# A change to a kernel

A Trainium2 kernel in raw Bass. Each change is traced through the code before it is run; then its result is given, and at the end why.

## The inputs

From the reference program:

~~~python
D_MODEL = 1024
BATCH = 1
SEQ = 256
DEPTH = 4
GRID_W = 64
CTX_LEN = 256
N_MIXERS = 3
EPS = 1e-6
NEG_INF = -1e30
ROPE_BASE = 10000.0
ADA_STD = 0.02
A_HEADS = 16
A_KV_HEADS = 4
A_HEAD_DIM = 64
A_WINDOW = 128
A_BLOCK = 128
A_WIDTH = A_HEADS * A_HEAD_DIM
A_KV_WIDTH = A_KV_HEADS * A_HEAD_DIM
A_IN = 2 * A_WIDTH + 2 * A_KV_WIDTH
B_HEADS = 8
B_NOPE = 128
B_ROPE = 64
B_VDIM = 128
B_Q_RANK = 256
B_KV_RANK = 128
B_BLOCK = 128
B_WIDTH = B_HEADS * B_VDIM
B_IN = B_Q_RANK + B_KV_RANK + B_ROPE + B_WIDTH
C_HEADS = 4
C_QK_DIM = 128
C_V_DIM = 256
C_QK_WIDTH = C_HEADS * C_QK_DIM
C_WIDTH = C_HEADS * C_V_DIM
C_CONV = 5
C_CHUNK = 128
C_IN = 2 * C_QK_WIDTH + 3 * C_WIDTH + 4 * C_HEADS
F_BIAS = 3.0
DEPTH_2 = 1
HEAD_DIM = 64
NSA_HEADS = 8
NSA_KV_GROUPS = 2
SWA_HEADS = 8
SWA_KV_GROUPS = 2
FOX_HEADS = 8
MIX_WIDTH = 8 * HEAD_DIM
N_BRANCH = 3
Q_BLOCK = 128
CMP_LEN = 32
CMP_STRIDE = 16
CMP_HIDDEN = 256
SLC_LEN = 64
SLC_TOPK = 8
NSA_WINDOW = 256
SWA_WINDOW = 128
def setup_inputs(seed=0):
    out = dict(first_inputs(seed))
    for name, value in second_inputs(seed + 1).items():
        if name != "x":
            out[name + "_2"] = value
    return out
def setup_inputs(seed=0):
    import zlib
    import numpy as np
    out = dict(_drawn_inputs(seed))
    spreads = {}
    factors = {'l0_sink': 8.0,
     'l1_g_qa': 3.462,
     'l3_sink': 8.0,
     'norm_mix_2': 3.319,
     'qk_gain_2': 5.247,
     'cmp_pos_2': 4.487,
     'sinks_2': 22.164,
     'conv_b_2': 6.197,
     'norm_ffn_2': 4.503}
    for name, (base, spread) in spreads.items():
        noise = np.random.default_rng([zlib.crc32(name.encode()), seed]).standard_normal(out[name].shape)
        drawn = base * np.exp(spread * noise) if base else spread * noise
        out[name] = jnp.asarray(drawn.astype(out[name].dtype))
    for name, factor in factors.items():
        out[name] = (out[name] * factor).astype(out[name].dtype)
    return out
~~~

## The kernel

This version passes the check below. Parts that the changes do not touch are left out, as marked.

~~~python
import math
from contextlib import ExitStack
import numpy as np
import concourse.bass as bass
from concourse import mybir
from concourse.alu_op_type import AluOpType as ALU
ACT = mybir.ActivationFunctionType
AX = mybir.AxisListType
F32 = mybir.dt.float32
F32R = mybir.dt.float32r
BF16 = mybir.dt.bfloat16
D = 1024
EPS = 1e-6
NEG = -1e30
LAT, CTX = (0, 1), (2, 3)
def _blocks(cols, ks):
    def lay(w):
        out = []
        for c in cols:
            wc = w[:, c]
            wc = wc.reshape(w.shape[0] // (128 * ks), ks, 128, len(c)).transpose(0, 2, 1, 3)
            out.append(wc.reshape(wc.shape[0], 128, ks * len(c)))
# ... lines 23 to 34 left out
def _split(cols, n):
    return [cols[i:i + n] for i in range(0, len(cols), n)]
def _gate_columns(w):
    out = np.zeros((w.shape[0], 128), w.dtype)
    for q, src in enumerate((4096, 4104, 4100, 4108)):
        out[:, 32 * q:32 * q + 4] = w[:, src:src + 4]
    return out
def _weights():
    w = {}
    pp = _pair_perm()
    def add(name, src, cols, ks, rows, pick=None):
        lay = _blocks(cols, ks)
        nb = len(cols) * rows // (128 * ks)
        w[name] = (src, (lambda a, lay=lay, pick=pick: lay(pick(a) if pick else a)), nb, ks * len(cols[0]))
# ... lines 49 to 82 left out
    for name in ("gate", "up"):
        add(f"f_{name}", f"w_{name}_2", _split(_r(0, 2816), 128), 8, D, pick=lay0)
# ... lines 85 to 169 left out
    for k, (src, n) in COLS.items():
# ... lines 171 to 188 left out
class Queue:
    def __init__(self, sem):
        self.sem, self.n, self.ops, self.seen = sem, 0, [], {}
    def wait(self, *toks):
        for t in toks:
            if t is None:
                continue
            if isinstance(t, list):
                self.wait(*t)
                continue
            sem, v = t
            if self.seen.get(id(sem), 0) < v:
                self.seen[id(sem)] = v
                self.ops.append(lambda e, sem=sem, v=v: e.wait_ge(sem, v))
    def run(self, fn, *toks):
        self.wait(*toks)
        self.ops.append(fn)
    def do(self, fn, *toks):
        self.wait(*toks)
        self.n += 1
        self.ops.append(lambda e: fn(e).then_inc(self.sem, 1))
        return (self.sem, self.n)
    def now(self):
        return (self.sem, self.n)
    def replay(self, e):
        for op in self.ops:
            op(e)
class Vec(Queue):
# ... lines 217 to 226 left out
    def rmax(self, out, a, *w):
        return self.do(lambda e: e.reduce_max(out, a, AX.X), *w)
# ... lines 229 to 232 left out
class Act(Queue):
# ... lines 234 to 241 left out
class Pe(Queue):
    def mm(self, out, lhsT, rhs, start, stop, *w, sig=False):
        fn = lambda e: e.matmul(out, lhsT, rhs, start=start, stop=stop)
        return self.do(fn, *w) if sig else self.run(fn, *w)
    def tr(self, out, a, ident, *w, sig=False):
        fn = lambda e: e.transpose(out, a, ident)
        return self.do(fn, *w) if sig else self.run(fn, *w)
class Banks:
    def __init__(self, ps):
        self.ps, self.held, self.last = ps, [False] * 8, [[] for _ in range(8)]
        self.given, self.n = [0] * 8, 0
    def take(self, pool):
        free = [b for b in pool if not self.held[b]]
        assert free, f"no bank free in {pool}"
        b = min(free, key=lambda b: self.given[b])
        self.held[b] = True
        return b
    def give(self, b, *toks):
        assert self.held[b]
        self.n += 1
        self.held[b], self.last[b], self.given[b] = False, list(toks), self.n
class Block:
    pass
class Stream:
    def __init__(self, n):
        self.n, self.order, self.split_n = n, [], 0
        self.raw, self.h, self.l, self.sem, self.others = [], [], [], [], []
        for i in range(NR):
            at = n.here(8 * SLOT)
            self.raw.append(n.at(f"w_raw{i}", [128, SLOT], F32, at))
            self.l.append(n.at(f"w_l{i}", [128, SLOT], F32R, at))
            self.h.append(n.at(f"w_h{i}", [128, SLOT], F32R, at + 4 * SLOT))
            self.sem.append(n.sem(f"w_dma{i}"))
        self.sem_h, self.sem_l = n.sem("w_rounded"), n.sem("w_rest")
        self.rounded = self.done = 0
    def loaded(self, j):
        return (self.sem[j % NR], 16 * (j // NR + 1))
    def next(self, name, i, ks, cols, raw=False, ahead=AHEAD):
        b = Block()
        b.j, b.name, b.i, b.words = len(self.order), name, i, ks * cols
        b.is_raw, b.free = raw, None
        s = b.j % NR
        b.nsplit = self.split_n
        if not raw:
            self.split_n += 1
        self.order.append(b)
        view = lambda t: t[:, 0:ks * cols].rearrange("p (k n) -> p k n", k=ks)
        b.raw, b.h, b.l = view(self.raw[s]), view(self.h[s]), view(self.l[s])
        if raw:
            b.ready = [self.loaded(b.j)]
        else:
            b.ready = [(self.sem_h, b.nsplit + 1), (self.sem_l, b.nsplit + 1)]
        self.split_to(b.j + ahead, b.j + max(ahead - 1, 0))
# ... lines 295 to 306 stand in the diff
            self.rounded += 1
        while self.done <= rest:
            self.n.V.ops.append(lambda e, j=self.done: self.rest(e, j))
            self.done += 1
    def round(self, e, j):
        if j < len(self.order) and not self.order[j].is_raw:
            b = self.order[j]
            s, w = j % NR, b.words
            e.wait_ge(*self.loaded(j))
            e.activation(self.h[s][:, 0:w], self.raw[s][:, 0:w], ACT.Copy).then_inc(self.sem_h, 1)
    def rest(self, e, j):
        if j < len(self.order) and not self.order[j].is_raw:
            b = self.order[j]
            s, w = j % NR, b.words
            e.wait_ge(self.sem_h, b.nsplit + 1)
            e.tensor_tensor(self.l[s][:, 0:w], self.raw[s][:, 0:w], self.h[s][:, 0:w].bitcast(F32),
                            ALU.subtract).then_inc(self.sem_l, 1)
    def after(self, fn, toks):
        q = Queue(None)
        q.run(fn, *toks)
        self.others.append((len(self.order) + NR - 1, q))
    def load(self, e):
        for b in self.order:
            while self.others and self.others[0][0] < b.j:
                self.others.pop(0)[1].replay(e)
            if b.j >= NR:
                e.wait_ge(*self.order[b.j - NR].free)
            src = self.n.w[b.name][b.i]
            e.dma_start(self.raw[b.j % NR][:, 0:b.words], src).then_inc(self.sem[b.j % NR], 16)
        for _, q in self.others:
            q.replay(e)
class Net:
    def __init__(self, nc, ctx, dram):
        self.nc, self.ctx, self.dram = nc, ctx, dram
        self.w = dram["w"]
        self.pos = (nc.sbuf_base + 31) // 32 * 32
        self.P, self.V, self.A, self.G = (k(self.sem(s)) for k, s in
                                          ((Pe, "pe"), (Vec, "dve"), (Act, "act"), (Vec, "pool")))
        self.S = Queue(self.sem("sp"))
        ps = ctx.enter_context(nc.psum_tensor("ps", [128, 8, 512], F32))
        self.ps = ps
        self.B = Banks(ps)
        self.dma_n = 0
        self.dense = DENSE
    def sem(self, name):
        return self.ctx.enter_context(self.nc.semaphore(name))
    def here(self, nbytes):
        p = self.pos
        self.pos += (nbytes + 31) // 32 * 32
        return p
    def at(self, name, shape, dt, off):
        return self.nc.alloc_sbuf_tensor_at(name, shape, dt, offset=off)
    def new(self, name, shape, dt=F32):
        return self.at(name, shape, dt, self.here(4 * int(np.prod(shape[1:]))))
# ... lines 361 to 369 stand in the diff
        q.run(lambda e: e.dma_start(out, src).then_inc(sem, 16), *toks)
        return (sem, 16)
    def fence(self):
        return [q.now() for q in (self.P, self.V, self.A, self.G)]
def drain(gen):
    for _ in gen:
        pass
def weave(main, other, num, den):
    owed = 0
    for _ in main:
        owed += num
        while owed >= den:
            owed -= den
            next(other, None)
    drain(other)
def braid(*gens):
    gens = list(gens)
    while gens:
        for g in gens[:]:
            if next(g, braid) is braid:
                gens.remove(g)
            else:
                yield
def paced(gen, k):
    for i, _ in enumerate(gen):
        if i % k == k - 1:
            yield
def chain(*gens):
    for g in gens:
        yield from g
DENSE = (0, 1, 2, 3)
PAIR = (0, 1)
TRANS = (4, 5)
ATT = (6, 7)
def dense_tok(n, name, first, nk, ks, cols, hT, groups, evac):
    nq = nk // ks
    held = []
    for group in groups:
        only, final = len(groups) == 1, group is groups[-1]
        bank = {}
        for q in range(nq):
            if group is groups[0]:
                held.append(n.W.next(name, first + q, ks, cols, ahead=AHEAD if only else min(AHEAD, NR - 1 - q)))
            c = held[q]
            for t in group:
# ... lines 415 to 417 left out
                out = n.bank(b, cols)
                last = final and t == group[-1]
                for s in range(ks):
                    k = q * ks + s
                    hh, hl = hT.h[:, k, t * 128:t * 128 + 128], hT.l[:, k, t * 128:t * 128 + 128]
                    n.P.mm(out, hh, c.h[:, s], k == 0, False, c.ready, hT.tok[k, t], n.B.last[b] if k == 0 else None)
                    n.P.mm(out, hh, c.l[:, s], False, False)
                    end = k == nk - 1
                    tok = n.P.mm(out, hl, c.h[:, s], False, end, sig=(s == ks - 1 and (last or end)))
                if last:
                    c.free = tok
                if q == nq - 1:
                    if last and not only:
                        n.W.split_to(held[0].j + NR, held[0].j + NR)
                    evac(t, b, tok)
                if t != group[-1]:
                    yield False
            if final and not only and q:
                n.W.split_to(held[0].j + NR - 2 + q, held[0].j + NR - 3 + q)
            yield q == nq - 1
def singles(tiles):
    return [(t,) for t in tiles]
def dense_ch(n, name, first, count, ks, cols, hT, t0, ntok, evac):
    for i in range(count):
        c = n.W.next(name, first + i, ks, cols)
        for g in range(cols // 128):
            b = n.B.take(n.dense)
            out = n.bank(b, ntok)
            for k in range(ks):
                wh, wl = c.h[:, k, g * 128:g * 128 + 128], c.l[:, k, g * 128:g * 128 + 128]
                hh, hl = hT.h[:, k, t0:t0 + ntok], hT.l[:, k, t0:t0 + ntok]
                tk = [hT.tok[k, t] for t in range(t0 // 128, (t0 + ntok) // 128)]
                n.P.mm(out, wh, hh, k == 0, False, c.ready, tk, n.B.last[b] if k == 0 else None)
                n.P.mm(out, wh, hl, False, False)
                tok = n.P.mm(out, wl, hh, False, k == ks - 1, sig=(k == ks - 1))
                if (k + 1) * ntok % 1024 == 0 and k < ks - 1:
                    yield False
            if g == cols // 128 - 1:
                c.free = tok
            evac(i * (cols // 128) + g, b, tok)
            yield True
class Parts:
    def __init__(self, h, l):
        self.h, self.l, self.tok = h, l, {}
def begin(n):
    n.x_ctx = n.pos + 8 * D
    X = n.new("x", [128, 4, D])
    n.X, n.xtok = X, {}
# ... lines 466 to 472 stand in the diff
    n.identr = n.new("identr", [128, 128], F32R)
    n.maskb = n.at("maskb", [128, 2, 128], BF16, n.here(512))
    n.identb = n.at("identb", [128, 128], BF16, n.here(256))
    n.selr = n.new("selr", [128, 2], F32R)
    n.phalf = n.new("phalf", [128, 8])
    n.epst = n.new("eps", [128, 1])
    n.st, n.mstat, n.pstat = n.new("st", [128, 128]), n.new("mstat", [128, 8]), n.new("pstat", [128, 16])
    n.cT, n.cu = n.new("cT", [128, 8, 32]), n.new("cu", [128, 2, 8])
    n.stage_at = n.pos
    n.stage = [n.new(f"stage{i}", [128, 512]) for i in range(2)]
    n.stage_tok = [None, None]
    at = n.here(4 * D)
    n.gt_at = at
    n.gt, n.gtl = n.at("gt_rows", [128, D], F32, at), n.at("gt_rest", [128, D], F32R, at)
# ... lines 487 to 497 stand in the diff
    n.ph_tok = n.G.memset(n.phalf[:], -0.5)
    v = n.V.stt(n.cu[:], n.cu[:], 1.0, n.cc[:], ALU.add, ALU.mult, a)
    n.cT_tok = n.V.ts(n.cT[:, :, 0:2].rearrange("p k v -> p v k"), n.cu[:], 0.5, ALU.mult, None, None, v, z)
    n.V.copy(n.identr[:], n.c["ident"], n.ctok)
    n.V.copy(n.identb[:], n.c["ident"])
    n.V.copy(n.selr[:], n.c["selb"])
def ada(n, pool, groups, bc=None, steps=(), lag=2, ahead=AHEAD, places=()):
    late, places = [], list(places)
    def tick():
        for x in late[:]:
            x[0] -= 1
            if x[0] <= 0:
                late.remove(x)
                x[1]()
    for i, b in groups:
        bank = n.B.take(pool)
        for half in range(2):
            for r in range(2):
                x = (2 * b + half) * 2 + r
                c = (n.W.aside(f"l{i}_ada", x, 4, 256, places.pop(0)) if places else
                     n.W.next(f"l{i}_ada", x, 4, 256, raw=True, ahead=ahead))
                for j in range(4):
                    tok = n.P.mm(n.ps[32 * j:32 * j + 32, bank, half * 256:half * 256 + 256], n.cT[:, 4 * r + j, :],
                                 c.raw[:, j], r == 0, r == 1, c.ready, n.cT_tok,
                                 n.B.last[bank] if half + r == 0 else None, sig=(j == 3))
                c.free = tok
                tick()
                yield
        if b < 4:
            s = n.stage_n % 2
            n.stage_n += 1
            v = n.A.copy(n.stage[s][:], n.bank(bank), tok, n.stage_tok[s])
            late.append([lag, lambda i=i, b=b, s=s, v=v: ada_mod(n, i, b, s, v, pool)])
        else:
            v = n.A.copy(n.gt[:, b * 512 - 2048:b * 512 - 1536], n.bank(bank), tok, n.gt_free)
            n.gt_tok.append(v)
        n.B.give(bank, v)
        if b == 5:
            row = n.dram[f"l{i}_b_ada"].unsqueeze(0)[:, 2048:3072]
            n.gt_tok.append(n.dma(n.A, n.gt[2:3, :], row, n.gt_tok))
            late += [[10 + 2 * x, lambda x=x: bc.step(x, pool)] for x in steps]
    while late:
        tick()
        yield
def ada_mod(n, i, b, s, v, pool):
    mod = n.mod[i % 2]
    mb = n.B.take(pool)
    out = n.bank(mb)
    for j in range(4):
        n.stage_tok[s] = n.P.mm(out[:, 2 * j:2 * j + 2], n.stage[s][:, j * 128:j * 128 + 128], n.c["sel"], True, True, v,
                                n.B.last[mb], sig=(j == 3))
    k = slice(2 * b, 2 * b + 2)
    bc = lambda name: n.v[name][:, k].unsqueeze(2).to_broadcast([128, 2, 2])
    pv = out[:, 0:8].rearrange("p (a k v) -> p a k v", a=2, v=2)
    t = n.V.tt(mod[:, 0, k], pv[:, 0], bc(f"l{i}_b_sh"), ALU.add, n.stage_tok[s], n.mod_last.get(i - 2), n.ctok)
    u = n.V.tt(mod[:, 1, k], pv[:, 1], bc(f"l{i}_b_sc"), ALU.add)
    n.B.give(mb, u)
    u = n.V.stt(mod[:, 1, k], mod[:, 1, k], 1.0, bc(f"l{i}_g_pre"), ALU.add, ALU.mult, u)
    n.mod_ready[i, b] = [t, u]
class Gate:
    def __init__(self, n, i, G, gpost, gth, free):
        self.n, self.G, self.gpost, self.gth, self.free = n, G, gpost, gth, free
        self.post = n.dma(n.S, gpost[:], n.dram[f"l{i}_g_post"].unsqueeze(0).to_broadcast([128, D]), free)
    def step(self, x, pool):
        n = self.n
        if x == 0:
            self.a = n.A.copy(self.gth[:], n.gt[:], n.gt_tok, self.free)
            self.l = n.V.tt(n.gtl[:], n.gt[:], self.gth[:].bitcast(F32), ALU.subtract, self.a)
            n.gt_tok, n.G_tok = [], []
            return
        lc, b = (x - 1) // 2, (x - 1) % 2
        bank = n.B.take(pool)
        sel = n.selr[:, lc:lc + 1].to_broadcast([128, 128])
        c = slice(b * 512, b * 512 + 512)
        n.P.mm(n.bank(bank), sel, self.gth[:, c], True, False, self.a, n.i_tok, n.B.last[bank])
        n.gt_free = n.P.mm(n.bank(bank), sel, n.gtl[:, c], False, True, self.l, sig=True)
        g = n.V.tt(self.G[lc][:, c], n.bank(bank), self.gpost[:, c], ALU.mult, n.gt_free, self.post, self.free)
        n.G_tok.append(g)
        n.B.give(bank, g)
    def all(self, pool, steps=range(5)):
        for x in steps:
            self.step(x, pool)
            yield
def rstd(n, out, ss, scale, *w):
    k = ss.shape[-1]
    v = n.V.ts(out, ss, scale, ALU.mult, EPS, ALU.add, *w)
    return n.G.tt(out, out, n.phalf[:, 0:k], ALU.pow, v, n.ph_tok)
class Rows:
    def __init__(self, n, hT, xn, hf, free, pool):
        self.n, self.hT, self.xn, self.hf, self.free, self.pool = n, hT, xn, hf, free, pool
        self.hf_tok, self.x = [None] * len(hf), 0
        self.xt, self.read = {}, [None] * len(xn)
    def stats(self, t):
        n, i, stat = self.n, t % len(self.xn), self.n.mstat[:, 2 * t:2 * t + 2]
        a = n.A.f(self.xn[i][:], n.X[:, t, :], ACT.Square, n.xtok[t], self.free, self.read[i], accum=stat[:, 0:1])
        self.xt[t] = rstd(n, stat[:, 1:2], stat[:, 0:1], 1.0 / D, a)
    def scaled(self, t):
        n = self.n
        self.xt[t] = n.V.ts(self.xn[t % len(self.xn)][:], n.X[:, t, :], n.mstat[:, 2 * t + 1:2 * t + 2], ALU.mult, None, None, self.xt[t])
    def norm(self, tiles):
        for t in tiles:
            self.stats(t)
            self.scaled(t)
    def step(self, tiles, kp, scale, bias, ready):
# ... lines 602 to 604 left out
        for s in range(2):
            for a, t in enumerate(tiles):
                k = 2 * kp + s
                tok = n.P.tr(n.bank(b)[:, s * w + a * 128:s * w + a * 128 + 128], self.xn[t % len(self.xn)][:, k * 128:k * 128 + 128],
                             n.c["ident"], self.xt[t], n.ctok, n.B.last[b], sig=(s == 1))
# ... lines 610 to 613 left out
        for s in range(2):
            k = 2 * kp + s
            v = n.A.f(f[:, s * w:s * w + w], n.bank(b)[:, s * w:s * w + w], ACT.Identity, tok, ready,
# ... lines 617 to 626 left out
class Post:
# ... lines 628 to 631 left out
    def evac(self, half):
        n = self.n
        def f(t, b, tok):
# ... lines 635 to 646 left out
            self.sum[t] = lambda: n.V.stt(n.X[:, t, :], self.yg[:, t, :], ss[:, 3:4], n.X[:, t, :], ALU.mult, ALU.add, g, v)
# ... lines 648 to 650 left out
    def add(self, t):
        self.n.xtok[t] = self.sum.pop(t)()
class Soft:
    def __init__(self, n, P, st, fence):
        self.n, self.P, self.st, self.fence = n, P, st, fence
        self.free, self.tok, self.was, self.at = [None] * len(P), {}, {}, {}
# ... lines 657 to 663 left out
        self.at[u] = [b, nh, w, scale, sink, v]
# ... lines 665 to 696 left out
    def cols(self, u, nb, pool, evac):
# ... lines 698 to 706 left out
def staged(n_units, lead, ring, soft, peak, cols, late, lag=1, early=True):
    assert 2 < lead < ring
    then, wait = [], []
    u = 0
    while u < n_units + lead or wait or then:
        last, then = then, []
# ... lines 713 to 716 left out
        if lead <= u < n_units + lead:
            cols(u - lead)
            wait += [(u + lag, f) for f in late]
            del late[:]
        last = [f() for f in last]
# ... lines 722 to 736 left out
def rope(n, src, A, B, t, heads, *w):
# ... lines 738 to 744 left out
    a = n.V.tt(A3, s3, cos, ALU.mult, n.ctok, *w)
# ... lines 746 to 762 left out
        src = n.bank(b).rearrange("p (a t) -> p a t", a=4)
# ... lines 764 to 770 left out
class Gqa:
    def __init__(self, n, i, base, last):
        self.n, self.i, self.last = n, i, last
        self.tiles = LAT if last else LAT + CTX
        self.T = 128 * len(self.tiles)
        kb = (dict(k=0, V=16, q=20, z=36, qs=46, A=54) if last else dict(q=32, k=64, V=80, z=84, qs=100, A=108))
        kb.update(og=114, P=115, PT=123, sink=129, P1=46 if last else 100)
        at = lambda name, shape, dt, k, o=0: n.at(f"l{i}_{name}", shape, dt, base + int((kb[k] + o) * 1024))
# ... lines 779 to 783 left out
        self.A = [at(f"ropeA{x}", [128, 512], F32, "A", 2 * x) for x in range(2)]
# ... lines 785 to 797 left out
    def load(self, fence):
        src = self.n.dram[f"l{self.i}_sink"].unsqueeze(0).to_broadcast([128, 16])
        self.sink_tok = self.n.dma(self.n.A, self.sink[:, 0:16], src, fence)
# ... lines 801 to 808 left out
    def kv(self, hT, fence, groups):
        n = self.n
        def evac(t, b, tok):
# ... lines 812 to 816 left out
            def rows():
# ... lines 818 to 826 left out
                if t in CTX:
# ... lines 828 to 830 left out
            def cols():
                self.qs_free[x], self.ktok[t] = stack_cols(
                    n, self.qs[x], st, lambda j: self.kT[j][:, :, t * 128:t * 128 + 128], TRANS)
            self.later.append([rows, None, None, cols])
# ... lines 835 to 843 left out
    def head_rows(self, t, b, tok, dst, done, fence):
# ... lines 845 to 847 left out
        src, st = [ps, tok], []
# ... lines 849 to 852 left out
        def rows():
            st.extend(stack_rows(n, src[0], src[1], self.qs[x][:], self.qs_free[x], 8))
            if t in CTX:
                n.B.give(b, *st)
            self.tmp[x] = st[1]
        def cols():
            self.qs_free[x], out = stack_cols(n, self.qs[x], st, dst, TRANS)
            done(out)
        self.later.append([rotate, rows, None, cols] if t in LAT else [rows, None, None, cols])
# ... lines 862 to 885 left out
    def units(self, g):
        out = [(g, j, i, [4 * g + j + 2 * a]) for i in LAT for j in range(2) for a in range(2)]
        if not self.last:
            out += [(g, j, t, [4 * g + j, 4 * g + j + 2]) for t in CTX for j in range(2)]
        return out
    def attention(self, groups, P, PT, fence, spool, tpool, opool, lead, lag):
# ... lines 892 to 895 left out
        def peak(u):
# ... lines 897 to 899 left out
            w = [self.qtok[g, t], n.B.last[b], [self.ktok[x] for x in (LAT + CTX if t in LAT else CTX)]]
# ... lines 901 to 916 left out
        def cols(u):
            g, j, t, hs = todo[u]
            x = u % len(PT)
            pt[x] = soft.cols(u, 4, tpool, lambda ps, tok: n.A.copy(PT[x][:], ps, tok, pt_free[x], fence))
            if t in CTX or hs[0] != 4 * g + j:
                late.append(lambda: values(g, j, t, [(u - 1) % len(PT), x] if t in LAT else [x, x]))
        def values(g, j, t, src):
            b = n.B.take(opool)
            for y, c in enumerate(LAT + CTX if t in LAT else CTX):
# ... lines 926 to 934 left out
        yield from staged(len(todo), lead, len(P), soft, peak, cols, late, lag)
# ... lines 936 to 959 left out
class Mla:
    tiles = LAT + CTX
    def __init__(self, n, base):
        self.n = n
        at = lambda name, shape, dt, kb: n.at(f"l1_{name}", shape, dt, base + int(kb * 1024))
# ... lines 965 to 972 left out
        self.A = [at(f"ropeA{x}", [128, 512], F32, 116 + 2 * x) for x in range(2)]
# ... lines 974 to 1078 left out
    def attention(self, fence, spool, tpool, opool):
        n = self.n
        todo = [(h, t) for h in range(8) for t in LAT + CTX]
# ... lines 1082 to 1084 left out
        def peak(u):
# ... lines 1086 to 1089 left out
            s0, ks = slice(t * 128, t * 128 + 128), slice(k0, 512)
            kt = [self.ptok[x] for x in (LAT + CTX if t in LAT else CTX)]
            n.P.mm(ps, self.qn[0][:, h, s0], self.kn[0][:, h, ks], True, False, self.qtok[h], self.ktok[h], n.B.last[b])
            n.P.mm(ps, self.qn[0][:, h, s0], self.kn[1][:, h, ks], False, False)
            n.P.mm(ps, self.qn[1][:, h, s0], self.kn[0][:, h, ks], False, False)
            n.P.mm(ps, self.qr[:, h, s0], self.pe[:, 0, ks], False, False, self.qrtok[t], kt)
            tok = n.P.mm(ps, self.qr[:, h, s0], self.pe[:, 1, ks], False, True, sig=True)
            s_last[h, t] = tok
            soft.peak(u, b, tok, 1, nk, 192.0 ** -0.5)
        def cols(u):
            h, t = todo[u]
            x, nc = u % 2, 4 if t in LAT else 2
            pt[x] = soft.cols(u, nc, tpool, lambda ps, tok: n.A.copy(self.PT[x][:, 0:nc * 128], ps, tok, self.pt_free[x], fence))
            late.append(lambda: values(h, t, x))
        def values(h, t, x):
            b = n.B.take(opool)
            for y, c in enumerate(LAT + CTX if t in LAT else CTX):
# ... lines 1107 to 1111 left out
        yield from staged(len(todo), 3, len(self.Pt), soft, peak, cols, late)
# ... lines 1113 to 1116 left out
class Mlstm:
    ORDER = ((2, 3, 0, 1), (3, 2, 1, 0))
    tiles = LAT + CTX
    KSCALE = 128.0 ** -0.5
    def __init__(self, n, base):
        self.n = n
        at = self.at = lambda name, shape, dt, kb: n.at(f"l2_{name}", shape, dt, base + int(kb * 1024))
        self.qk = at("qk", [128, 8, 512], F32, 32)
        self.va = at("va", [128, 4, 4, 257], F32, 48)
        self.col = at("col", [128, 16, 2, 4], F32, 64.125)
# ... lines 1127 to 1146 left out
        h = {LAT: at("h_lat", [128, 2, 1024], F32, 0), CTX: at("h_ctx", [128, 2, 1024], F32, 40)}
        self.h = {t: h[g][:, t % 2, :] for g in h for t in g}
        self.hf = [at(f"fhf{x}", [128, 512], F32, 101 + 2 * x) for x in range(2)]
        self.pT = {CTX: [at(f"pTc{p}", [128, 8, 256], F32R, 8 + 8 * x) for x, p in enumerate("hl")],
# ... lines 1151 to 1153 left out
    def gates(self, hT, fence):
        n, r, sc = self.n, self.r, self.sc
        V, A = n.V, n.A
        cst = n.dram["cst"]
        tk = {k: n.dma(n.S, r[k][:], cst[0:64, CONST_AT[k][0]:CONST_AT[k][0] + 512], fence) for k in ("scan_mul", "scan_add")}
# ... lines 1159 to 1187 left out
        def maxima():
# ... lines 1189 to 1198 left out
            for d in range(2):
                i = slice(32 * d, 32 * d + 4), slice(64 + 32 * d, 68 + 32 * d)
                V.tt(self.pick[:, 4 * d:4 * d + 4], n.c["ident"][:, i[0]], n.c["ident"][:, i[1]], ALU.add, n.ctok, fence)
            x["M"] = V.tt(self.negMr[64:128], self.negM[:], self.negMr[0:64].bitcast(F32), ALU.subtract, a0)
            x["nm"] = A.f(r["nm"][:], r["nm"][:], ACT.Exp, nm, scale=-1.0)
        def columns():
# ... lines 1205 to 1210 left out
            for k in range(2):
                v = V.copy(self.col[:, 8 * k:8 * k + 8], n.bank(b[k]).rearrange("p (k d h) -> p k d h", d=2, h=32)[:, :, :, 0:4], p, fence)
                n.B.give(b[k], v)
            x["col"] = v
        def last():
# ... lines 1216 to 1223 left out
            self.ctok = [w, V.ts(self.col[:, 4:8], self.col[:, 4:8], 0.5 * self.KSCALE, ALU.mult, None, None, x["col"])]
            self.Mtok = x["M"]
        def evac(g, b, tok):
            ps = n.bank(b)
            bias = n.v["l2_b_gate"]
            x["ig"] = V.ts(r["ig"][:], ps[0:64, :], bias[0:64, 0:1], ALU.add, None, None, tok, n.ctok, fence)
            x["f"] = V.ts(r["lf"][:], ps[64:128, :], bias[0:64, 1:2], ALU.add, None, None, tok, n.ctok, fence)
# ... lines 1231 to 1233 left out
    def qkv(self, hT, fence):
# ... lines 1235 to 1238 left out
        def evac(k, b, tok):
# ... lines 1240 to 1243 left out
            def conv():
                y = self.qk[:, k, :].rearrange("p (s t) -> p s t", s=2)
                v = n.V.ts(y, xp[:, :, 0:256], w[:, 5 * k:5 * k + 1], ALU.mult, None, None, a, n.ctok, fence)
# ... lines 1247 to 1302 left out
    def chunks(self, fence, pool):
        n = self.n
        ctok, dtok = {}, {}
        steps = [(d, c) for c in range(4) for d in range(2)]
        kE = lambda d, c: self.k0[d][:] if c == 0 else self.kt[:, self.ORDER[d][c], :]
        at = {}
# ... lines 1309 to 1318 left out
        def weights(x):
# ... lines 1320 to 1323 left out
            for h in range(4):
                a = n.A.f(D[:, h * 128:h * 128 + 128], n.bank(b)[:, h * 128:h * 128 + 128], ACT.Exp, p, free, self.ctok, fence,
                          bias=self.col[:, t, d, h:h + 1])
            n.B.give(b, a)
            at[x] = a
        def masked(x):
# ... lines 1330 to 1333 left out
            if c < 3:
                e = self.col[:, 4 + t, d, :].unsqueeze(2).to_broadcast([128, 4, 128])
                ke = n.G.tt(kE(d, c).rearrange("p (h s) -> p h s", h=4), self.kt[:, t, :].rearrange("p (h s) -> p h s", h=4),
                            e, ALU.mult, self.kttok[t], self.ctok, fence, n.G.now())
# ... lines 1338 to 1343 left out
        for x, (d, c) in enumerate(steps):
# ... lines 1345 to 1347 left out
            D = lambda h: self.Dt[x][:, h * 128:h * 128 + 128]
# ... lines 1349 to 1356 left out
            if c:
                bd = n.B.take(pool)
                two = n.bank(bd, 8).rearrange("p (h x) -> p h x", x=2)
                for h in range(4):
                    p = n.P.mm(two[:, h], q(h), self.C[:, 4 * d + h, 255:257], True, True, ctok[4 * d + h], n.B.last[bd], sig=True)
            a = self.col[:, 12 + t, d, :]
# ... lines 1363 to 1366 left out
            w = n.V.tt(dn[:, 1], dn[:, 1], self.col[:, 8 + t, d, :], ALU.max, w)
# ... lines 1368 to 1417 left out
            for h, (b, p2) in enumerate(bc):
                r8 = 4 * d + h
                out = n.bank(b, 257)
                if c == 0:
                    ctok[r8] = n.V.copy(self.C[:, r8, :], out, p2, fence)
                else:
                    ctok[r8] = n.V.stt(self.C[:, r8, :], self.C[:, r8, :], self.aend[:, r8, t:t + 1], out, ALU.mult, ALU.add,
                                       p2, p, ctok[r8])
                n.B.give(b, ctok[r8])
# ... lines 1427 to 1478 left out
    def out_parts(self):
        class View:
            def __init__(s, pT, x):
                s.pT, s.x = pT, x
            def __getitem__(s, ix):
                p, k, t = ix
                g = LAT if t.start < 256 else CTX
# ... lines 1486 to 1489 left out
class Units:
# ... lines 1491 to 1498 left out
        self.base, self.at = self.u, {}
# ... lines 1500 to 1549 left out
    def cols(self, d, pool, fence):
# ... lines 1551 to 1569 left out
class Mixers:
    def __init__(self, n, base):
        self.n, self.base = n, base
        at = lambda name, shape, dt, kb: n.at(f"m_{name}", shape, dt, base + int(kb * 1024))
        self.at = at
# ... lines 1575 to 1609 left out
    def tables(self, fence):
# ... lines 1611 to 1615 left out
        cs = lambda k, p=128: n.dram["cst"][0:p, CONST_AT[k][0]:CONST_AT[k][0] + CONST_AT[k][1]]
        g = n.dma(n.S, gb[:].rearrange("p a d -> p (a d)"),
                  n.dram["qk_gain_2"].rearrange("l a d -> l (a d)").to_broadcast([128, 384]), fence)
        s = n.dma(n.S, sm[:, 0:8], n.dram["sinks_2"].to_broadcast([128, 8]))
        self.hm, self.sel4, self.row31 = sm[:, 16:24], sm[:, 24:56], sm[:, 56:57]
        o = CONST_AT["hm"][0]
        self.stok = [n.dma(n.S, sm[:, 16:57], n.dram["cst"][:, o:o + 41])]
        t = [n.dma(n.S, tab[0:32, :], n.dram["rel_bias_2"]), n.V.memset(tab[32:33, :], NEG, fence)]
        o = {k: n.dma(n.S, oh[k][:], cs("oh_nsa" if k == "a" else "oh_swa", 33)) for k in "ab"}
# ... lines 1625 to 1629 left out
        for x, k in ((1, "b"), (0, "a")):
# ... lines 1631 to 1635 left out
            w = n.dma(n.S, scr.rearrange("p h m -> h p m"), vec[:].unsqueeze(1).to_broadcast([8, 128, 384]), v)
            self.diag[k] = bass.AP(tensor=scr.tensor, offset=127, ap=[[8 * 384 - 1, 128], [384, 8], [1, 256]]), w
            yield
    def bias(self, kind, fence):
        src, w = self.diag[kind]
        self.bt_tok[kind] = self.n.dma(self.n.S, self.BT[kind][:], src, w, fence)
    def normed(self, ps, nh, tok, fence, gain=None):
# ... lines 1643 to 1649 left out
        def total():
            s = n.A.f(sq, kn, ACT.Square, a, self.qs_free[x], fence)
            v = n.V.do(lambda e: e.tensor_reduce(st[:, 0:nh], h3(sq), AX.X, ALU.add), s, self.tmp[x])
# ... lines 1653 to 1737 left out
    def proj_cmp(self, fence):
# ... lines 1739 to 1741 left out
        def evac(g, b, tok):
# ... lines 1743 to 1748 left out
            def positions():
                for half in range(2):
                    s8 = src[:, 0:16:2, half:half + 15]
                    pos = n.v["cmp_pos"][:, 16 * w + 8 * half:16 * w + 8 * half + 8].unsqueeze(2).to_broadcast([128, 8, 15])
                    self.x_tok.append(n.V.tt(self.Xc[:, w, 8 * half:8 * half + 8, 16 * gg:16 * gg + 15], s8, pos, ALU.add, a, z, n.ctok))
            self.later.append([None, positions])
        yield from self.dense(dense_ch(n, "m_cmp", 0, 4, 8, 128, self.hT, 0, 256, evac))
    def forget(self, fence):
        n = self.n
        V, A = n.V, n.A
# ... lines 1759 to 1762 left out
        at = lambda name, kb: n.at(f"m_{name}", [8, 256], F32, self.base + int(kb * 1024))
        f, e1, one, c = at("f", 117), at("fe", 118), at("fone", 119), at("fc", 120)
        o = V.memset(one[:], 1.0, fence)
        v = V.ts(f[:], n.ps[0:8, b, 0:256], n.v["forget"][0:8], ALU.add, None, None, p, n.ctok, fence)
# ... lines 1767 to 1778 left out
        self.c_read = n.dma(n.S, scr, f[:], ng)
        self.cbc_tok = n.dma(n.S, self.cbc[:].rearrange("p h t -> p (h t)"),
# ... lines 1781 to 1791 left out
    def compress(self, fence, pool):
        n = self.n
        w2s = n.dram["cmp_w2_2"].rearrange("l w (c p) d -> p (l w) c d", p=128)
        w2t = n.dma(n.S, self.w2[:], w2s, fence)
        b = n.B.take(pool)
        for w in range(2):
            for r in range(4):
                c = n.W.next(f"cmp_w1{w}", r, 4, 256, raw=True)
                for j in range(4):
                    tok = n.P.mm(n.ps[32 * j:32 * j + 32, b, w * 256:w * 256 + 256], self.Xc[:, w, 4 * r + j, :], c.raw[:, j],
                                 r == 0, r == 3, c.ready, self.x_tok, n.B.last[b], sig=(j == 3))
# ... lines 1803 to 1877 left out
        v = n.V.do(lambda e: e.tensor_reduce(sm, L2, AX.X, ALU.add), a)
# ... lines 1879 to 1897 left out
    def attend(self, kind, spool, tpool, opool, fence, lead):
# ... lines 1899 to 1927 left out
        def cols(u):
            U.cols(done[u], tpool, fence)
# ... lines 1930 to 1951 left out
        yield from staged(len(todo), lead, U.NP, U, peak, cols, late, 1, False)
# ... lines 1953 to 1987 left out
def add_rows(n, half):
    def evac(t, b, tok):
        sl = slice(half * 512, half * 512 + 512)
        v = n.V.tt(n.X[:, t, sl], n.bank(b), n.X[:, t, sl], ALU.add, tok, n.xtok[t])
        n.B.give(b, v)
        n.xtok[t] = [v] if half == 0 else [n.xtok[t], v]
    return evac
def plain_rows(n, name, base, kb, tmp, hf, f):
    at = lambda nm, shape, dt, k: n.at(f"{name}_{nm}", shape, dt, base + int(k * 1024))
# ... lines 1997 to 2001 left out
    r.at = lambda tiles, kp: r.step(tiles, kp, lambda k: g[:, k:k + 1], lambda k: 0.0, n.ctok)
    return r
def last_out(n, name, x, evac, rows):
    drain(dense_tok(n, name, 0, 8, 2, 512, x, [LAT], evac(0)))
    half = dense_tok(n, name, 4, 8, 2, 512, x, singles(LAT), evac(1))
    tiles(half, 1)
    n.W.split_to(len(n.W.order) + 1, len(n.W.order) + 1)
    rows.norm((0,))
    return half
def second_mix(n, base, m, rows, half, post):
    m.hT = rows.hT
    post.hold = 1
    drain(half)
    f = [[w for _, w in m.diag.values()]]
    first = m.proj_q("c", f, singles(LAT))
# ... lines 2017 to 2019 left out
    rows.norm((1,))
    drain(upto(first, 1))
# ... lines 2022 to 2025 left out
    m.stok.append(n.dma(n.S, m.causal[:], n.dram["cst"][:, CONST_AT["causal"][0]:CONST_AT["causal"][0] + 256], f))
    drain(upto(first, 3))
    rows.at((1,), 0)
    for kp in range(1, 4):
        rows.at((1,), kp)
        drain(upto(first, 1))
    drain(first)
    f = [f, n.fence()]
    drain(m.proj_bkv(f))
# ... lines 2035 to 2053 left out
    drain(m.branch("a", f))
# ... lines 2055 to 2058 left out
    drain(upto(half, 2))
    for kp in range(4):
        rows.at((0,), kp)
    drain(half)
    rows.norm((1,))
    return rows
def second_ffn(n, base, rows):
# ... lines 2066 to 2069 left out
    at = lambda nm, shape, dt, k: n.at(f"f_{nm}", shape, dt, base + int(k * 1024))
# ... lines 2071 to 2082 left out
    def conv(k):
        i = k % 4
        v = n.V.ts(y[i][:], xp[i][:, 0:256], w[:, 3 * k:3 * k + 1], ALU.mult, cb[:, k:k + 1], ALU.add, y_tok[k], y_free[i], n.ctok, f)
# ... lines 2086 to 2101 left out
    for k in range(23):
        if k < 22:
            drain(dense_ch(n, "f_gate", k, 1, 8, 128, hT, 0, 256, lambda g, b, tok: padded(k, b, tok)))
        if k:
            gated(k - 1)
        if k < 22:
            drain(dense_ch(n, "f_up", k, 1, 8, 128, hT, 0, 256, lambda g, b, tok: up.update({k: (b, tok)})))
# ... lines 2109 to 2111 left out
    for half in range(2):
        drain(dense_tok(n, "f_down", 11 * half, 22, 2, 512, ff, [LAT], add_rows(n, half)))
def upto(gen, steps):
    for _ in range(steps):
        next(gen, None)
        yield
# ... lines 2118 to 2121 left out
def rows_of(n, i, base, kb, tmp, free, nx=2, hf=None):
    at = lambda name, shape, dt, k: n.at(f"l{i}_{name}", shape, dt, base + int(k * 1024))
    hT = Parts(at("hTh", [128, 8, 512], F32R, kb), at("hTl", [128, 8, 512], F32R, kb + 16))
    hf = tmp + 4 * nx if hf is None else hf
    r = Rows(n, hT, [at(f"xn{x}", [128, D], F32, tmp + 4 * x) for x in range(nx)],
             [at(f"hf{x}", [128, 512], F32, hf + 2 * x) for x in range(2)], free, TRANS)
    mod = n.mod[i % 2]
    def step(tiles, kp):
        lc = tiles[0] // 2
        r.step(tiles, kp, lambda k: mod[:, 1, k, lc:lc + 1], lambda k: mod[:, 0, k, lc:lc + 1], n.mod_ready[i, kp])
        n.mod_last[i] = n.mod_read
    r.at = step
    return r
def ends(n, i, base, kb, ntiles, at_kb=None):
    at = lambda name, shape, dt, k: n.at(f"l{i}_{name}", shape, dt, base + int(k * 1024))
    g0, g1, gpost, gth, junk, yg = at_kb or (kb, kb + 4, kb + 8, kb + 12, kb + 12, kb + 16)
    G = [at(f"G{x}", [128, D], F32, k) for x, k in enumerate((g0, g1))]
    gpost, gth = at("gpost", [128, D], F32, gpost), at("gth", [128, D], F32R, gth)
    junk, yg = [at(f"junk{x}", [128, 512], F32, junk + 2 * x) for x in range(2)], at("yg", [128, ntiles, D], F32, yg)
    return (G, gpost, gth), Post(n, G, yg, junk, n.pstat)
def turn(n, i, og, post, rows, order=(LAT, CTX), beside=None):
    first, second = order
    half = dense_tok(n, f"l{i}_out", 0, 8, 2, 512, og, singles(first + second), post.evac(0))
    if beside:
        weave(beside, upto(half, 8), 8, 14)
    drain(half)
    half = dense_tok(n, f"l{i}_out", 4, 8, 2, 512, og, singles(first + second), post.evac(1))
    tiles(half, 2)
    n.W.split_to(len(n.W.order) + 1, len(n.W.order) + 1)
    rows.norm(first)
    tiles(half, 1)
    post.hold = second[1]
    for kp in range(4):
        if kp % 2 == 0:
            drain(upto(half, 1))
        rows.at(first, kp)
    drain(half)
    n.W.split_to(len(n.W.order) + 3, len(n.W.order) + 3)
    post.add(second[1])
    rows.norm(second)
def begin_proj(first, rows, second=CTX):
    tiles(first, 1)
    for kp in range(4):
        drain(upto(first, 1))
        rows.at(second, kp)
# ... lines 2167 to 2177 stand in the diff
    for kp in range(4):
        drain(upto(mod, 2))
        r.at(LAT, kp)
        r.at(CTX, kp)
        drain(upto(kv, 4))
        drain(upto(mod, 2))
    drain(kv)
    return r.hT, m
def layer_gqa(n, i, base, hT, m, mix=None):
    f = n.fence()
    tables = mix.tables(f) if mix else iter(())
    next(tables, None)
    drain(m.q(0, hT, f))
    next(tables, None)
    drain(m.z(0, hT, f))
    next(tables, None)
    m.flush()
    n.dense = PAIR
    att = m.attention((0, 1), m.Pt[0], m.PT[0], f, (2, 3), TRANS, ATT, 3, 2)
    steps = 2 * len(m.units(0))
    weave(att, chain(m.q(1, hT, f), m.z(1, hT, f)), 8 * len(m.tiles), steps)
    m.flush()
    f = n.fence()
    n.stage_tok = [f, f]
    if mix:
        mix.bias("b", f)
    gate, post = ends(n, i, base, 97 if i == 3 else 0, len(m.tiles))
    groups = [(i, 4), (i, 5)] + ([(i + 1, b) for b in range(4)] if i < 3 else [])
    att = m.attention((2, 3), m.Pt[1], m.PT[1], f, (2, 3), TRANS, ATT, 5, 2)
    weave(att, ada(n, PAIR, groups, Gate(n, i, *gate, f), range(5)), 4 * len(groups) + 2, steps)
    n.dense = DENSE
    post.free = n.fence()
    return post
def layer_mla(n, base, rows):
    hT = rows.hT
    f = n.fence()
    m = Mla(n, base)
    begin_proj(m.latents(hT, f), rows)
    f = n.fence()
    for half in range(2):
        drain(m.z(half, hT, f))
    m.flush()
    f = n.fence()
    drain(m.queries(f))
    m.flush()
    f = n.fence()
    drain(m.keys(f))
    f = n.fence()
    weave(m.attention(f, (2, 3), TRANS, ATT), ada(n, PAIR, [(1, 4), (1, 5)] + [(2, b) for b in range(4)]), 26, 32)
    f = n.fence()
    gate, post = ends(n, 1, base, 80, len(m.tiles))
    drain(Gate(n, 1, *gate, f).all(TRANS))
    post.free = f
    return m, post
def layer_mlstm(n, base, rows):
    hT = rows.hT
    f = n.fence()
    m = Mlstm(n, base)
    begin_proj(m.v(0, hT, f, singles(m.tiles)), rows)
    f = n.fence()
    drain(m.gates(hT, f))
    qk, other = m.qkv(hT, f), chain(m.v(1, hT, f, [m.tiles]), m.og(0, hT, f))
    n.dense = ATT
    for _ in range(8):
        n.dense = ATT
        tiles(qk, 1)
        n.dense = DENSE
        drain(upto(other, 4))
    m.flush()
    f = n.fence()
    weave(m.prepare(f, ATT), m.og(1, hT, f), 16, 4)
    n.dense = PAIR
    m.h_free = None
    steps = m.chunks(f, (3, 4, 5, 6, 7))
    weave(upto(steps, 14), chain(m.zg(0, hT, f), m.zg(1, hT, f)), 32, 14)
    m.flush()
    f = m.h_free = n.fence()
    m.g4_tok = n.V.ts(m.g4[:], n.v["l2_g_head"], 0.25, ALU.mult, None, None, f)
    gate, post = ends(n, 2, base, 0, len(m.tiles), (97, 105, 109, 28, 113, 48))
    gate, ctx = Gate(n, 2, *gate, f), m.finish(CTX, [f, m.g4_tok], (2,))
    mod = paced(ada(n, PAIR, [(3, 0), (3, 1), (2, 4), (2, 5), (3, 2), (3, 3)], gate, range(5)), 2)
    drain(braid(upto(steps, 6), upto(mod, 5), upto(ctx, 3)))
    gate.free = n.fence()
    drain(braid(steps, mod, ctx))
    f = n.fence()
    lat = m.finish(LAT, [f, m.g4_tok], TRANS)
    n.dense = DENSE
    post.free = f
    return m, post, lat
def build(nc, dram, last=99):
# ... lines 2268 to 2282 stand in the diff
        rows = rows_of(n, 1, base, 64, 96, n.fence())
        turn(n, 0, m.out_parts(), post, rows)
        if last >= 1:
            m, post = layer_mla(n, base, rows)
            rows = rows_of(n, 2, base, 0, 66, n.fence())
            turn(n, 1, m.out_parts(), post, rows)
        if last >= 2:
            m, post, lat = layer_mlstm(n, base, rows)
            rows = rows_of(n, 3, base, 65, 121, n.fence(), hf=40)
            turn(n, 2, m.out_parts(), post, rows, (CTX, LAT), lat)
        if last >= 3:
            f = n.fence()
            m = Gqa(n, 3, base, True)
            m.load(f)
            m.start()
            begin_proj(m.kv(rows.hT, f, singles(CTX + LAT)), rows, LAT)
            mix = Mixers(n, base)
            post = layer_gqa(n, 3, base, rows.hT, m, mix if last >= 4 else None)
            rows = plain_rows(n, "m", base, 65, 89, 36, n.fence())
            half = last_out(n, "l3_out", m.out_parts(), post.evac, rows)
            if last < 4:
                drain(half)
        if last >= 4:
            rows = second_mix(n, base, mix, rows, half, post)
        if last >= 5:
            second_ffn(n, base, rows)
        outs = []
        for t in (range(4) if "dbg" in dram and last < 4 else LAT):
            dst = dram["dbg"][t] if "dbg" in dram else dram["out"][0][t * 128:t * 128 + 128, :]
            outs.append(n.dma(n.A, dst, n.X[:, t, :], n.xtok[t]))
        with nc.Block() as blk:
            @blk.sync
            def _(e):
                n.W.load(e)
                for t in outs:
                    e.wait_ge(*t)
            @blk.scalar
            def _(e):
                n.A.replay(e)
            @blk.vector
            def _(e):
                n.V.replay(e)
            @blk.gpsimd
# ... lines 2326 to 2333 left out
def lay_out(nc, inputs):
    arrays, dram, w = {}, {}, {}
    def add(name, a):
        a = np.ascontiguousarray(a)
        arrays[f"in_{name}"] = a
        return nc.dram_tensor(f"in_{name}", a.shape, mybir.dt.from_np(a.dtype), kind="ExternalInput").ap()
    for name, (src, lay, nb, words) in WEIGHTS.items():
        w[name] = add(name, lay(np.asarray(inputs[src])))
        assert w[name].shape == (nb, 128, words) or tuple(w[name].shape) == (nb, 128, words)
    dram["w"] = w
    for name in ["x", "ctx"] + ROWS:
        dram[name] = add(name, np.asarray(inputs[name]))
    dram["cst"] = add("cst", np.concatenate(list(CONST.values()), axis=1))
    dram["col"] = add("col", _columns(inputs))
    dram["out"] = nc.dram_tensor("out_0", (1, 256, D), F32, kind="ExternalOutput").ap()
    return arrays, dram
def kernel(**inputs):
# ... lines 2351 to 2353 left out
    arrays, dram = lay_out(nc, inputs)
    build(nc, dram)
    r = run_bass_kernel_spmd(nc, [arrays], core_ids=[0])
    return r.results[0]["out_0"]
~~~

## The check

Each version is built for the chip and then run in the instruction-level simulator with its race detector on. The run must end, and the outputs must be finite and agree with the reference within bounds. A version can fail by a data race, a semaphore race, a deadlock, NaN or inf, wrong values, a read of memory that it has not written, or a refusal by the build. The simulator fills memory that was never written with NaN and refuses most reads of bytes that still belong to an earlier tile. The race detector takes semaphore waits and drains, with what follows from them, as order. Queue order serves between TensorE's matmuls and transposes, except in the row-tile case below; on another engine it does not order a compute instruction's write after an earlier compute instruction's read, whatever the distance. It also counts as data races, when nothing orders them, two engines on one PSUM bank and 32-partition quadrant, reads included; two matmuls from different row tiles of one tiling mode into one bank and quadrant; and two Pool instructions in which different Q7 cores both read or both write the same 16 partitions, the cores being counted from each operand's start partition. A wait on an engine's compute instruction covers its earlier compute instructions. Most reads of SBUF or PSUM bytes last written under another tensor's name are refused, padding included.

## Change 1, to the kernel above

~~~diff
--- before.py
+++ after.py
@@ -295,12 +295,14 @@
         return b
     def aside(self, name, i, ks, cols, at):
         b, n = Block(), self.n
-        t, sem, src = n.at(f"w_{name}{i}", [128, ks * cols], F32, at), n.sem(f"w_{name}{i}"), n.w[name][i]
-        b.raw, b.ready = t[:].rearrange("p (k n) -> p k n", k=ks), [(sem, 16)]
-        q = Queue(None)
-        q.run(lambda e: e.dma_start(t[:], src).then_inc(sem, 16))
+        t = n.at(f"w_{name}{i}", [128, ks * cols], F32, at)
+        b.raw, b.ready = t[:].rearrange("p (k n) -> p k n", k=ks), [self.first(t[:], n.w[name][i])]
+        return b
+    def first(self, out, src):
+        sem, q = self.n.dma_sem(), Queue(None)
+        q.run(lambda e: e.dma_start(out, src).then_inc(sem, 16))
         self.others.append((len(self.order) - 1, q))
-        return b
+        return (sem, 16)
     def split_to(self, last, rest):
         while self.rounded <= last:
             self.n.A.ops.append(lambda e, j=self.rounded: self.round(e, j))
@@ -361,9 +363,11 @@
     def bank(self, b, n=512, dt=F32):
         v = self.ps[:, b, 0:n]
         return v if dt is F32 else v.bitcast(dt)
+    def dma_sem(self):
+        self.dma_n += 1
+        return self.sem(f"dma{self.dma_n}")
     def dma(self, q, out, src, *toks):
-        self.dma_n += 1
-        sem = self.sem(f"dma{self.dma_n}")
+        sem = self.dma_sem()
         if q is self.S:
             self.W.after(lambda e: e.dma_start(out, src).then_inc(sem, 16), toks)
             return (sem, 16)
@@ -466,7 +470,7 @@
     cst, col = n.new("cst", [128, CONST_W]), n.new("col", [128, COL_W])
     o = COL_AT["c"][0]
     n.cc = n.new("cc", [128, 2, 8])
-    n.cc_tok = n.dma(n.A, n.cc[:].rearrange("p v k -> p (v k)"), n.dram["col"][:, o:o + 16])
+    n.cc_tok = n.W.first(n.cc[:].rearrange("p v k -> p (v k)"), n.dram["col"][:, o:o + 16])
     n.ctok = [n.dma(n.A, cst[:], n.dram["cst"][:, 0:CONST_W]), n.dma(n.A, col[:], n.dram["col"])]
     n.c = {k: cst[:, a:a + m] for k, (a, m) in CONST_AT.items() if a < CONST_W}
     n.v = {k: col[:, a:a + m] for k, (a, m) in COL_AT.items()}
@@ -487,11 +491,9 @@
     n.gt_free, n.gt_tok = None, []
     n.mod = [n.new(f"mod{i}", [128, 2, 8, 2]) for i in range(2)]
     n.stage_n = 0
-def load_x(n):
-    for t in range(4):
-        src = n.dram["x"] if t < 2 else n.dram["ctx"]
-        src = src.rearrange("a t d -> (a t) d")[(t % 2) * 128:(t % 2) * 128 + 128, :]
-        n.xtok[t] = n.dma(n.A, n.X[:, t, :], src)
+def load_x(n, t):
+    src = n.dram["x"] if t < 2 else n.dram["ctx"]
+    n.xtok[t] = n.W.first(n.X[:, t, :], src.rearrange("a t d -> (a t) d")[(t % 2) * 128:(t % 2) * 128 + 128, :])
 def condition(n):
     a = n.A.f(n.cu[:], n.cc[:], ACT.Tanh, n.cc_tok, scale=0.5)
     z = n.V.memset(n.cT[:], 0.0)
@@ -2167,11 +2169,16 @@
     drain(first)
 def layer_first(n, base, m, mask):
     r = rows_of(n, 0, base, 0, 32, None, 4)
-    r.norm(LAT)
     kv = m.kv(r.hT, n.i_tok, [LAT + CTX])
     places = [base + 1024 * k for k in (52, 56, 60, 84, 88, 92, 96, 115, 119, 123)]
     mod = ada(n, ATT, [(0, kp) for kp in range(4)], lag=2, ahead=2, places=places)
-    drain(upto(mod, 4))
+    for t in LAT:
+        drain(upto(mod, 1))
+        load_x(n, t)
+        r.norm((t,))
+    drain(upto(mod, 2))
+    for t in CTX:
+        load_x(n, t)
     r.norm(CTX)
     mask()
     m.start()
@@ -2268,15 +2275,14 @@
     with ExitStack() as ctx:
         n = Net(nc, ctx, dram)
         n.mod_ready, n.mod_last = {}, {}
+        n.W = Stream(n)
         begin(n)
-        n.W = Stream(n)
         base = n.pos
         wm = n.at("wmask", [128, 256], F32, base + 114 * 1024)
         t = n.dma(n.A, wm[:], dram["cst"][:, CONST_AT["wmask"][0]:CONST_AT["wmask"][0] + 256])
         n.i_tok = []
         m = Gqa(n, 0, base, False)
         m.load(None)
-        load_x(n)
         condition(n)
         hT, m = layer_first(n, base, m, lambda: n.i_tok.append(n.V.copy(n.maskb[:].rearrange("p a b -> p (a b)"), wm[:], t)))
         post = layer_gqa(n, 0, base, hT, m)
~~~

### Trace

1. The hunks in order.
 - `Stream.aside`: the DMA into the placed tile now goes through a new method `first(out, src)`. That method takes a semaphore from `dma_sem()`, builds a queue with one `dma_start`, appends `(len(self.order) - 1, q)` to `others` and returns `(sem, 16)`.
 - `Net`: `dma_sem` is factored out of `dma`, with the same counter and names `dma{n}`.
 - `begin`: `n.cc` is loaded through `n.W.first` instead of the ACT queue.
 - `load_x(n, t)`: it loads one tile of `n.X` through `n.W.first` and sets `n.xtok[t]`.
 - `layer_first`: the x loads and row norms are interleaved with the first four steps of `ada`.
 - `build`: `Stream(n)` is created before `begin(n)`, and the old `load_x(n)` call is gone.

2. `first` itself. `sem, q = self.n.dma_sem(), Queue(None)` binds both locally, and the lambda closes over this call's `out`, `src` and `sem`, so there is no late binding across calls. `q.run(fn)` without tokens adds only the function, so `Queue(None)` never touches its missing semaphore. One DMA raises its own semaphore by 16, and users wait for 16. The Trainium skill's DMA page says that the full 16 means all data landed and asks for one semaphore per transfer in flight, which holds here. `Queue.seen` is keyed by `id(sem)`. Could an id be reused? The lambda stays in `others` until `load` runs inside the Block, after all recording, so each object lives long enough.

3. Return shapes. In `aside`, `b.ready = [self.first(...)]` is a list with one tuple; `wait` recurses into lists and unpacks `sem, v`. `n.cc_tok` and `n.xtok[t]` are plain tuples, as `dma` returned. `b.free` is set later by `c.free = tok` in `ada`, and `load` reads `free` only for blocks in `order`; aside blocks are not there. Closed.

4. Semaphore count and names. Before: one for cc, four for x, ten named `w_l0_ada{x}`. After: one, four and ten, all `dma{n}`, with the counter raised before each name. The ring's own are `w_dma{i}`, so no name is repeated and the total is the same.

5. Construction order. `Stream.__init__` uses `n.here`, `n.at` and `n.sem`, all ready after `Net.__init__`; `n.w` is set there too. `begin` now calls `n.W.first`, and `n.W` exists by then. `self.others` is created on the first line of `__init__`. Closed by `n.W = Stream(n)` standing directly above `begin(n)`.

6. Addresses. `here` rounds every size up to 32 bytes, starting from a `pos` that is a multiple of 32. The same set of sizes in another order gives the same sum, so `base` is unchanged and the top of SBUF does not move. Inside `begin`, `n.x_ctx = n.pos + 8 * D` is taken just before X: 8192 bytes is two rows of 4096, so it still names X tile 2. `stage_at` and `gt_at` are taken at their own allocations, so they move with their tiles. The relative order inside `begin` is kept. Does anything reach from the end of `mod1` into the ring, or below `base`? Every printed use of `base` adds a non-negative offset; some placements by `x_ctx`, `stage_at` and `gt_at` are left out, and the verdict does not rest on them.

7. Issue order on SP. `load` pops `others` while `others[0][0] < b.j`. The cc load is appended with `order` empty, so its index is -1 and it is replayed before block 0. Next, trace `layer_first`: the generator `mod` gives step 1, which calls `aside` with place 52 (index -1); then x0 (-1); step 2, place 56; x1; steps 3 and 4, places 60 and 84; x2 and x3. No printed line calls `W.next` in that span, since `places` has ten entries and only four are popped. So SP issues cc, ada0, x0, ada1, x1, ada2, ada3, x2, x3 with no wait in front of any of them.

8. Can a `first` entry get stuck behind an `after` entry at the head of the list? `after` uses `len(order) + NR - 1`, which can be larger than a following `first` index. `after` is reached only by `dma` with `n.S`. Printed calls before layer 0's attention use `n.A`: cst, col, sink and wmask. The first printed `n.S` call is in `Gate`, after all ten asides. `m.start()` is not printed, but x0 to x3 and the first four asides are recorded before it. Closed for every moved load.

9. Deadlock by engine. ACT waits for cc in `condition` at the Tanh, then for xtok[0] at the first Square. Neither SP entry waits on anything. PE waits for `c.ready` and `n.cT_tok`; cT comes from VectorE after the Tanh. SP's first blocking wait is `order[b.j - NR].free` at block NR, long after. ACT's own cst, col, sink and wmask DMAs stand before its first wait. There is no cycle.

10. The interleaved norms. For t = 0: `upto(mod, 1)` records four matmuls; `tick()` finds `late` empty, so only PE gets work, besides the DMA that `aside` records for SP. Then `load_x(n, 0)` sets `n.xtok[0]` before `stats(0)` reads it. For t = 1 the same. Then `upto(mod, 2)` finishes the fourth yield, which stands before the `n.A.copy` into `n.stage`. Four yields in all match the old `upto(mod, 4)`. ACT and VectorE therefore see stats 0, scaled 0, stats 1, scaled 1, then CTX, in the same sequence as before; PE's sequence is unchanged too.

11. Buffers of the norms. `rows_of(..., 0, 32, None, 4)` gives four `xn` tiles at 32, 36, 40 and 44 KiB and hf at 48 and 50. With `t % 4` no tile is shared among the four rows. Places 52, 56, 60 and 84 of 4 KiB each lie clear of these and of hT at 0 to 32. The `mstat` columns are 2t and 2t + 1, disjoint per tile.

12. Reads of X without its token. The first readers are `stats(t)` with `n.xtok[t]` on ACT, and `scaled(t)` on VectorE with `self.xt[t]`, whose Pool `rstd` follows VectorE's wait on the Square. That chain covers the DMA. For cc, the Tanh waits `cc_tok`, and the VectorE `stt` that reads `n.cc` waits `a`. Does a wait that vanished with the old ACT DMAs matter? `load_x` had no tokens, so moving it removes no wait, and cst, col and wmask keep their own tokens (`n.ctok`, `t`).

13. Operand legality. SP and ACT are both HWDGE issuers; all copies are float32 to float32 with 128 partitions outermost, 64 bytes or 4 KiB per row. Nothing is cast or accumulated, so the DMA page's limits are met.

14. Weighing. No fault has been found. The riskiest new access is the ACT Square on `n.X[:, t, :]`, now loaded by another engine's stream at a later point of recording; it closes by `n.xtok[t]` being set in `load_x` immediately before `r.norm((t,))`, and by index -1 letting SP issue it unconditionally. The remaining doubt is the ring's move relative to left-out placements. The forecast is a pass.

Verdict before the run: it passes the check (chance of passing: 94 in 100).

### Result

The version failed with a data race.

~~~text
RaceCondition: Single-core race (core 0)
READ(cst_68) without proper synchronization with prior op WRITE(cst_68) that updates dma2 to 16, but this READ only waited on dma2 >= 0. The prior op is SDMA packets on HWDGE queue of Activation (qActDynamicHW) engines 0,1,2,3,4,5,6,7,8,9,10,11,12,13,14,15 (#0 on engine 0).
Prior Instruction I-1190 : ACT DMACopy out=[dt.float32@cst_68_set:[[388, 128], [1, 388]]] in=[dt.float32@in_cst_set:[[2733, 128], [1, 388]]] queue=qActDynamicHW mode=Copy oob_is_err=True cce_op=AluOpType.bypass single_packet=False ant_dge_precooked=True  update:S[dma2]+=16
Current Instruction I-8184 :  PE Matmult wait:S[act]>=6 out=[dt.float32@ps_set+3072:[[4096, 128], [1, 2]]] in=[dt.float32@cst_68_set+384:[[388, 128], [1, 2]], dt.float32@stage0_82_set:[[512, 128], [1, 128]]] start_tensor_calc=True stop_tensor_calc=True tile_size=(128, 128) tile_position=(0, 0) 
~~~

## Trying a fix

The message pairs the DMA into `cst_68` (raises `dma2`) with a PE matmul that reads it and `stage0`, waiting only for `act` >= 6. In `ada_mod` that is `n.c["sel"]`, with tokens `v` and `n.B.last[mb]`. Tanh, four Squares and the stage copy make 6. Formerly each Square waited for an x load issued on ACT's queue behind cst, whose increments on the same 16 engines land after cst's earlier writes; `v` passed that on. `n.W.first` in `load_x` moved x to SP's queue, so this cover is gone. `n.cT_tok` precedes VectorE's wait for `n.ctok`, so it gives none either. The matmul must wait for `n.ctok` itself. The other printed first readers of cst and col already carry it or follow one on their queue, so `load_x` can stay moved.

~~~diff
--- before.py
+++ after.py
@@ -548,5 +548,5 @@
     for j in range(4):
         n.stage_tok[s] = n.P.mm(out[:, 2 * j:2 * j + 2], n.stage[s][:, j * 128:j * 128 + 128], n.c["sel"], True, True, v,
-                                n.B.last[mb], sig=(j == 3))
+                                n.ctok, n.B.last[mb], sig=(j == 3))
     k = slice(2 * b, 2 * b + 2)
     bc = lambda name: n.v[name][:, k].unsqueeze(2).to_broadcast([128, 2, 2])
~~~

PE waits for `dma2` and `dma3` at 16 before its first read of `sel`, and queue order covers its later reads. Both DMAs stand on ACT before that engine's first wait, so no cycle arises, and no engine count, semaphore or byte is added. What remains is a second reader, in a left-out line, that leaned on the same ACT queue order, such as one of the sink or the mask; the printed ones carry tokens. A pass is likely. Chance of passing: 88 in 100.

The patched version passed the check.

The run confirms that the missing wait was the fault, and the check found no second one; the patched version was not run on a chip. The patch cures the fault: PE now waits for `dma2` before it reads the selector. `n.ctok` also holds the load of `col`, which this matmul does not read, a small surplus of order. No part of the change is given up, and no other printed place needs mending.

## Why change 1 failed

The deciding rule is that a compute instruction that reads what a DMA on ACT's queue writes needs a wait that implies that DMA's full count, 16 here. By the Trainium skill's DMA page a semaphore increment lands only after every earlier write from that SDMA engine, which is what the old waits for x lent to the constants. A chip is exposed too: nothing orders SP's x loads after ACT's `cst` load, so the selector may be read before it lands.

The trace in hindsight. Step 12 went wrong: "`load_x` had no tokens, so moving it removes no wait, and cst, col and wmask keep their own tokens". It looked at what the moved DMAs wait for, not at what a wait on their completion had implied for earlier DMAs on the ACT queue. It also took for granted that every reader of `cst` names `n.ctok`. Walking PE up to the matmul in `ada_mod` shows only `c.ready`, `n.cT_tok`, bank tokens and `v`, and bank 6, reused as `mb`, has only `v` as its last token. No step visited `ada_mod`; the patched version adds the token there. Step 9 listed the ACT DMAs only for deadlock, and step 14 repeats step 12's error by naming the Square as the riskiest access. Step 5 has a slip without effect: `self.others` is created on the second line of `Stream.__init__`, not the first. The counts of steps 4 and 10 hold.

To carry over. When a DMA moves to another issuing queue, list the DMAs issued before it on the old queue and check that each access that depends on one of them still has a wait that implies its completion, its own or one passed on, since the wait on the moved DMA may have been covering them.
